# A change to a kernel

A Trainium2 kernel in raw Bass. Each change is traced through the code before it is run; then its result is given, and at the end why.

## The inputs

From the reference program:

~~~python
D_MODEL = 1024
BATCH = 1
SEQ = 512
DEPTH = 2
GRID_W = 64
CTX_LEN = 256
HEAD_DIM = 64
GROUP_W = D_MODEL // 4
A_HEADS = GROUP_W // HEAD_DIM
A_KV = A_HEADS // 2
B_HEADS = GROUP_W // HEAD_DIM
B_KV = B_HEADS // 2
F_CH = 64
F_GROUPS = GROUP_W // F_CH
R_HEADS = GROUP_W // HEAD_DIM
MIX_W = 4 * GROUP_W
Q_BLOCK = 128
WINDOW = 128
RET_CHUNK = 128
ROPE_THETA = 10000.0
FF_DIM = -(-8 * D_MODEL // (3 * 256)) * 256
ALPHA = (2.0 * DEPTH) ** 0.25
BETA = (8.0 * DEPTH) ** -0.25
NORM_EPS = 1e-6
NEG_INF = -1e30
F32 = jnp.float32
SPLITS = (A_HEADS * HEAD_DIM, A_KV * HEAD_DIM, A_KV * HEAD_DIM,
          B_HEADS * HEAD_DIM, B_KV * HEAD_DIM, B_KV * HEAD_DIM,
          F_GROUPS * F_CH,
          GROUP_W, GROUP_W, GROUP_W, GROUP_W)
SPLIT_IDX = tuple(int(i) for i in np.cumsum(SPLITS)[:-1])
IN_W = sum(SPLITS)
kernel_name = 'hybrid_parallel_group_dit_block'
_drawn_inputs = setup_inputs
def setup_inputs(seed: int = 0) -> dict:
    key = jax.random.key(seed)
    ks = jax.random.split(key, 20)
    D = D_MODEL
    def nrm(k, shape, s):
        return jax.random.normal(k, shape, F32) * s
    gamma0 = 1.0 - 2.0 ** (-5.0 - jnp.arange(R_HEADS, dtype=F32))
    decay_logit = jnp.log(gamma0 / (1.0 - gamma0))
    return {
        'x': nrm(ks[0], (BATCH, SEQ, D), 1.0),
        'c': nrm(ks[1], (BATCH, D), 1.0),
        'ctx': nrm(ks[2], (BATCH, CTX_LEN, D), 1.0),
        'c_ctx': nrm(ks[3], (D,), 1.0),
        'w_mod': nrm(ks[4], (DEPTH, D, 6 * D), 0.5 * D ** -0.5),
        'b_mod': nrm(ks[5], (DEPTH, 6 * D), 0.02),
        'w_in': nrm(ks[6], (DEPTH, D, IN_W), D ** -0.5),
        'a_q_norm': 1.0 + nrm(ks[7], (DEPTH, HEAD_DIM), 0.02),
        'a_k_norm': 1.0 + nrm(ks[8], (DEPTH, HEAD_DIM), 0.02),
        'b_sink': nrm(ks[9], (DEPTH, B_HEADS), 0.5),
        'f_mix': nrm(ks[10], (DEPTH, F_GROUPS, F_CH, F_CH), F_CH ** -0.5),
        'r_decay': decay_logit[None, None, :] + nrm(ks[11], (DEPTH, 2, R_HEADS), 0.05),
        'r_gn_w': 1.0 + nrm(ks[12], (DEPTH, GROUP_W), 0.02),
        'w_out': nrm(ks[13], (DEPTH, MIX_W, D), BETA * MIX_W ** -0.5),
        'ln1_w': 1.0 + nrm(ks[14], (DEPTH, D), 0.02),
        'ln1_b': nrm(ks[15], (DEPTH, D), 0.02),
        'w_gate_up': nrm(ks[16], (DEPTH, D, 2 * FF_DIM), D ** -0.5),
        'w_down': nrm(ks[17], (DEPTH, FF_DIM, D), BETA * FF_DIM ** -0.5),
        'ln2_w': 1.0 + nrm(ks[18], (DEPTH, D), 0.02),
        'ln2_b': nrm(ks[19], (DEPTH, D), 0.02),
    }
def setup_inputs(seed=0):
    import zlib
    import numpy as np
    out = dict(_drawn_inputs(seed))
    spreads = {}
    factors = {'ctx': 3.921,
     'c_ctx': 2.954,
     'b_mod': 5.306,
     'a_q_norm': 33.922,
     'a_k_norm': 29.09,
     'b_sink': 25.64,
     'r_gn_w': 51.831}
    for name, (base, spread) in spreads.items():
        noise = np.random.default_rng([zlib.crc32(name.encode()), seed]).standard_normal(out[name].shape)
        drawn = base * np.exp(spread * noise) if base else spread * noise
        out[name] = __import__('jax').numpy.asarray(drawn.astype(out[name].dtype))
    for name, factor in factors.items():
        out[name] = (out[name] * factor).astype(out[name].dtype)
    return out
~~~

## The kernel

This version passes the check below. Parts that the changes do not touch are left out, as marked.

~~~python
from contextlib import ExitStack
import numpy as np
import concourse.bass as bass
from concourse import mybir
ALU = mybir.AluOpType
ACT = mybir.ActivationFunctionType
F32 = mybir.dt.float32
R32 = mybir.dt.float32r
AX = mybir.AxisListType.X
P = 128
D = 1024
DEPTH = 2
CTX, SEQ = 256, 512
TOK = CTX + SEQ
NT = TOK // P
CT = CTX // P
HD = 64
# ... lines 18 to 63 left out
    for half, items in FFN_MODS.items():
# ... lines 65 to 73 left out
def tables():
# ... lines 75 to 93 left out
    ch = np.zeros((P, 2, P))
    for g in range(2):
        s = slice(g * HD, g * HD + HD)
        ch[s, 0, s] = np.cos(a) / np.sqrt(HD)
        ch[s, 1, s] = -np.sin(a) / np.sqrt(HD)
# ... lines 99 to 106 left out
def build(nc, x, c, ctx_in, c_ctx, w_mod, b_mod, w_in, a_q_norm, a_k_norm, b_sink, f_mix, r_decay,
# ... lines 108 to 110 left out
    with stack:
        base = (nc.sbuf_base + 63) // 64 * 64
        at = [base]
# ... lines 114 to 121 left out
        HI_END = at[0]
        act_lo = place("act_lo", [P, KC, TOK], R32)
        LO_END = at[0]
        fill_acc = place("fill_acc", [P, 2, 512], offset=LO_END - 12288)
        g_mat = place("g_mat", [P, 2, 256], offset=LO_END - 4096)
# ... lines 127 to 130 left out
        PR = at[0]
# ... lines 132 to 140 left out
        u_four = place("u_four", [P, 2, TOK], offset=PR + 49152)
        post = place("post", [P, 2, 512], offset=PR + 55296)
        rope_grid = place("rope_grid", [P, 4, 2, HD], offset=PR + 60160)
# ... lines 144 to 151 left out
        v_decay = nc.alloc_sbuf_tensor_at("v_decay", [P, NT, 4, 2, HD], F32, offset=RING_AT)
        q_decay = place("q_decay", [P, 2, 2, TOK], offset=BR)
        state = place("state", [P, 2, 2, 5, HD], offset=PR + 12288)
# ... lines 155 to 162 left out
        four_ab = place("four_ab", [P, NT, 512], offset=HI_END - 12288)
# ... lines 164 to 184 left out
        rope_seq = place("rope_seq", [P, 4, 2, HD])
# ... lines 186 to 188 left out
        qk_w = place("qk_w", [P, 2, HD])
# ... lines 190 to 222 left out
        ps = stack.enter_context(nc.psum_tensor("ps", [P, 8, 512], F32))
        sems = {}
        def sem(*name):
            key = "_".join(str(n) for n in name)
            if key not in sems:
                sems[key] = stack.enter_context(nc.semaphore(key))
            return sems[key]
# ... lines 230 to 236 left out
        col_out, col_read = sem("col_out"), sem("col_read")
        gate_summed, gate_row_ready, gate_out, gate_read = (sem("gate_summed"), sem("gate_row_ready"), sem("gate_out"),
# ... lines 239 to 248 left out
        def token_parts(l):
            return [(0, 384), (384, 384)] if l < DEPTH - 1 else [(CTX, SEQ)]
        def kv_only(l, b, t):
            return l == DEPTH - 1 and b < 2 and t < CT
# ... lines 253 to 274 left out
        GATE_NO = {(l, seg, i): 4 * l + 2 * s + i for l in range(DEPTH) for s, seg in enumerate(("modG", "modC")) for i in range(2)}
        GATE_OUT = {}
        n_out = 0
        for item in sorted(GATE_NO, key=GATE_NO.__getitem__):
            GATE_OUT[item] = n_out
            n_out += streams_of(item)
        def gates_before(m):
            return sum(streams_of(item) for item in GATE_NO if GATE_NO[item] < m)
# ... lines 283 to 305 left out
        def part_place(l, f, gu, r):
            c0 = r * 256 + (0 if l < DEPTH - 1 else CTX)
# ... lines 308 to 321 left out
        def attn_pairs(l):
            pairs = []
            for g in "AB":
                lat, ctx = [(t, b) for t in LAT for b in range(2)], [(t, b) for t in tiles_of(l) if t < CT for b in range(2)]
# ... lines 326 to 331 left out
                for t, b in queries:
                    if t < CT:
# ... lines 334 to 336 left out
                    else:
                        keys = [0, 1] + [k for k in (t - 1, t, t + 1) if CT <= k < NT]
# ... lines 339 to 341 left out
            if i:
                return ps[:, 2 * a:2 * a + 2, :].rearrange("p b n -> p (b n)")
            if l < DEPTH - 1:
                return ps[:, 4 + a, :]
            return ps[:, 4 + 2 * a:6 + 2 * a, :].rearrange("p b n -> p (b n)")
        def probs_slot(m):
            return probs[:, m % 5, :] if m % 5 < 3 else probs_more[:, m % 5 - 3, :]
        def chunks(pair):
            return (2 * len(pair[3]) + 3) // 4
        def chunks_to(l, i, which=(0, 1, 2)):
            return sum(c in which for pair in attn_pairs(l)[:i] for c in range(chunks(pair)))
        def attn_columns(l):
            return {4 * n + 6: item for n, item in enumerate(FILL[:4])} if l == 0 else {}
        def ret_items(l):
            return [(c, lat) for c in range(2) for lat in ((True, False) if l < DEPTH - 1 else (True,))]
        def ret_tiles(lat):
            return LAT if lat else ALL[:CT]
        def ret_score_bank(l, c, lat, a):
            return (0 if lat else 2) + a if l < DEPTH - 1 else 2 + 2 * c + a
        def ret_out_bank(l, c, lat):
            return 4 + 2 * c + (not lat) if l < DEPTH - 1 else 6 * c
        def ret_out(l, c):
            return [(slice(CTX, TOK), ret_out_bank(l, c, True))] + ([(slice(0, CTX), ret_out_bank(l, c, False))] if l < DEPTH - 1 else [])
        def ab_bank(l, n):
            return (0, 6, 4, 5, 0, 6)[n] if l < DEPTH - 1 else (0, 4, 5, 6)[n]
        SCANS = ((0, 1, 2, 3, 4), (1, 0, 5, 4, 3))
        def state_sums(t):
            return ps[:, 1 + t // 2, (t % 2) * 256:(t % 2) * 256 + 256].rearrange("p (c d e) -> p c d e", c=2, d=2)
        FILL = [(0, "modB", i) for i in range(4)] + [(0, "modG", i) for i in range(2)]
        def summed_wait(e, item):
            if item in COL_NO:
                e.wait_ge(col_out, COL_NO[item] + 1)
            else:
                e.wait_ge(gate_summed, GATE_NO[item] + 1)
        def ffn_acc(half, n):
            items = FFN_MODS[half]
            return n % 3 if half == (0, 1) else 0 if items[n][1] != "modC" else 1 + items[n][2]
        def ffn_sum_chunk(half, n):
            last = max(f for f in range(HALF) for _, m, _, part in FFN_WHEN[half][f] if m == n and part == 3)
            return last + (3 if (half, n) == ((0, 0), 0) else 2)
        def ffn_units(half):
            return sum(len(f) for h in FFN_MODS if h <= half for f in FFN_WHEN[h])
        def ffn_units_to(half, n):
            return max(u for f in range(HALF) for u, m, _, _ in FFN_WHEN[half][f] if m == n) + 1
        def norm_cols(key):
            return (key[0], "modB") if key[1] == 1 else (key[0] + 1, "modA")
        def norm_tiles(key):
            return len(tiles_of(key[0]))
# ... lines 390 to 394 left out
        def signals(name, l):
# ... lines 396 to 403 left out
            return {
# ... lines 405 to 412 left out
                "g_done": 1, "g_ready": 1, "ab_done": nt, "ab_ready": nt, "four_done": 4 if need_ctx else 2,
# ... lines 414 to 419 left out
        def need(e, name, l, n):
            before = NORMS[:NORMS.index(l)] if isinstance(l, tuple) else range(l)
            e.wait_ge(sem(name), n + sum(signals(name, k) for k in before))
        block = stack.enter_context(nc.Block())
        @block.sync
        def _(sp):
# ... lines 426 to 432 left out
            def send_paired(u, w):
                unit_release_wait(sp, u - 2)
                src = w.rearrange("(g a b d) c -> a d g b c", g=2, a=2, b=2)
                for a in range(2):
                    for g in range(2):
                        dst = stage[a * HD:(a + 1) * HD, u % 2, g * 1024:(g + 1) * 1024].rearrange("p (b c) -> p b c", b=2)
# ... lines 439 to 441 left out
            def gate_bias(l, seg, i):
                b, m = MOD_BLOCKS[seg][i], GATE_NO[(l, seg, i)]
# ... lines 444 to 460 left out
            for t in range(CT):
# ... lines 462 to 475 left out
            for l, seg in ORDER:
# ... lines 477 to 480 left out
                if seg == "gu1" and l < DEPTH - 1:
                    for i in range(2):
                        gate_bias(l + 1, "modG", i)
                if seg in MOD_BLOCKS:
                    for i, b in enumerate(MOD_BLOCKS[seg]):
                        if seg == "modG":
# ... lines 487 to 515 left out
            for n, t in enumerate(LAT):
                sp.wait_ge(sem("x_ready"), n + 1)
                sp.dma_start(out[0, (t - CT) * P:(t - CT + 1) * P, :], X[:, t, :]).then_inc(sem("out_sent"), 16)
            sp.wait_ge(sem("out_sent"), 16 * len(LAT))
        @block.gpsimd
        def _(pool):
# ... lines 522 to 527 left out
            def attention(l):
                for i, (g, t, b, keys) in enumerate(attn_pairs(l)):
# ... lines 530 to 539 left out
                    if 8 <= i < 8 + NT:
                        nc.gpsimd.tensor_tensor(v_decay[:, i - 8, :, :, :],
                                                v_ret[:, i - 8, :].rearrange("p (h e) -> p h e", h=4).unsqueeze(2).to_broadcast([P, 4, 2, HD]),
                                                zeta[:, :, :].unsqueeze(3).to_broadcast([P, 4, 2, HD]), ALU.mult).then_inc(sem("v_decayed"), 1)
# ... lines 544 to 582 left out
        def _(pe):
# ... lines 584 to 587 left out
            def keep_clock(bank, n):
                for _ in range(n):
                    nc.tensor.matmul(ps[:, bank, 0:P], ident_r[:, :], ident_r[:, :], start=True, stop=True, skip_group_check=True)
            def start_rows(n, bank):
                for h in range(2):
                    i = 2 * (n % 2) + h
                    pe.wait_ge(start_mod_in[i], 16 * (1 + n // 2))
                    for j in range(4):
                        k = 4 * h + j
                        mm = nc.tensor.matmul(ps[32 * j:32 * j + 32, bank, :], c_pairs[:, 2 * k:2 * k + 32],
                                              start_mod[i][:, j * 512:(j + 1) * 512], start=(h == 0), stop=(h == 1),
                                              skip_group_check=True)
                    mm.then_inc(sem("start_mod_used"), 1)
            def start_columns(n, bank):
# ... lines 602 to 622 left out
            def fill_rows(half):
# ... lines 624 to 626 left out
                for k in range(KC):
                    j = k % 4
                    mm = nc.tensor.matmul(ps[32 * j:32 * j + 32, 7, 256:512], c_pairs[:, 2 * k:2 * k + 32],
                                          stage[:, u % 2, k * 256:(k + 1) * 256], start=(k < 4), stop=(k >= 4),
                                          skip_group_check=True)
                mm.then_inc(mod_used, 1)
            def fill_columns(n):
                pe.wait_ge(fill_read, 2 * n + 2)
                for q in range(4):
                    mm = nc.tensor.matmul(ps[:, 1, 488 + 2 * q:490 + 2 * q], fill_acc[:, n % 2, q * P:(q + 1) * P], pick_row[:, :],
                                          start=True, stop=True, skip_group_check=True)
# ... lines 638 to 641 left out
            def gate_sums(item, acc, bank):
                n = streams_of(item)
                for o in range(n):
                    mm = nc.tensor.matmul(ps[0:2, bank, :], pick[:, o, :], acc[:, o, :], start=(o == 0), stop=(o == n - 1))
                mm.then_inc(gate_summed, 1)
            def mod_gates(l, seg, bank):
                for i in range(2):
                    m, n = GATE_NO[(l, seg, i)], GATE_OUT[(l, seg, i)]
                    pe.wait_ge(gate_row_ready, m + 1)
                    pe.wait_ge(bias_row_in[m % 2], 16 * (m // 2 + 1))
                    for o in range(streams_of((l, seg, i))):
                        if n + o >= 2:
                            pe.wait_ge(gate_read, n + o - 1)
                        nc.tensor.matmul(ps[:, bank + (n + o) % 2, :], sel[:, o:o + 1].to_broadcast([3, P]), mod_row[:, m % 2, :],
# ... lines 656 to 748 left out
            def attention(l):
                pairs = attn_pairs(l)
                total = len(pairs)
                rows = [slice(0, HD), slice(HD, P)]
                pe.wait_ge(sem("mask_set"), 1)
                need(pe, "sink_set", l, 1)
                def scores(i):
# ... lines 756 to 759 left out
                    if g == "B":
                        for a in range(2):
                            h = 2 * a + b
                            nc.tensor.matmul(flat[a][:, n:n + 2], ones_r[rows[a], :].to_broadcast([HD, P]),
                                             sink_r[rows[a], h:h + 2], start=True, stop=True, skip_group_check=True)
# ... lines 765 to 772 left out
                    for c0, k0, m in runs:
                        edge = g == "B" and t >= CT
                        masks = [(kk, 0 if kk < t else 1) for kk in range(k0, k0 + m) if edge and kk >= CT and kk != t]
                        for a in range(2):
                            last[a] = nc.tensor.matmul(flat[a][:, c0:c0 + m * P], qk[rows[a], b, t * P:(t + 1) * P],
                                                       qk[rows[a], 2, k0 * P:(k0 + m) * P],
                                                       start=True, stop=not masks, skip_group_check=True)
                        for a in range(2):
                            for j, (kk, which) in enumerate(masks):
                                o = c0 + (kk - k0) * P
                                last[a] = nc.tensor.matmul(flat[a][:, o:o + P], ident_r[:, :], mask_r[:, which, :],
                                                           start=False, stop=(j == len(masks) - 1), skip_group_check=True)
# ... lines 785 to 800 left out
                def values(i):
# ... lines 802 to 813 left out
                    for j, k in enumerate(keys):
                        for a in range(2):
                            mm = nc.tensor.matmul(ps[rows[a], 7, 0:P], v_attn[g][:, k, rows[a]],
                                                  probs_T[i % 2][:, (a * n + j) * P:(a * n + j + 1) * P],
                                                  start=(j == 0), stop=(j == n - 1), skip_group_check=True)
# ... lines 819 to 844 left out
            def key_values(l):
                need(pe, "v_decayed", l, NT)
                for t in ALL:
                    d0, d1 = 1 if t == SCANS[1][2] else 0, 1 if t == LAT[0] else 2
                    for c in range(2):
                        for a in range(2):
                            h, half = 2 * c + a, slice(a * HD, (a + 1) * HD)
                            mm = nc.tensor.matmul(state_sums(t)[half, c, d0:d1, :], k_tok[:, NT - 1 - t, h * HD:(h + 1) * HD],
                                                  v_decay[:, t, h, d0:d1, :], start=True, stop=True, skip_group_check=True)
                mm.then_inc(sem("state_sums"), 1)
            def channel_mix(l):
                need(pe, "mix_in", l, 80)
                for ch in range(2):
                    for w in range(2):
                        mm = nc.tensor.matmul(ps[:, 0, ch * 256 + w * P:ch * 256 + (w + 1) * P], chan[:, w, :], mix_bd[:, ch, :],
                                              start=True, stop=True, skip_group_check=True)
                mm.then_inc(sem("g_done"), 1)
            def fourier(l):
                need_ctx = l < DEPTH - 1
                tiles = tiles_of(l)
                if l == 0:
                    for i in range(2):
                        fill_gates(i)
                need(pe, "g_ready", l, 1)
                if attn_columns(l):
                    pe.wait_ge(col_read, COL_NO[FILL[3]] + 1)
                for n, t in enumerate(tiles):
                    if l == 0 and 2 <= n < 4:
                        pe.wait_ge(gate_row_ready, GATE_NO[(0, "modG", n - 2)] + 1)
# ... lines 874 to 881 stand in the diff
                retention_scores(l, 0)
                if l == DEPTH - 1:
                    retention_scores(l, 1)
                need(pe, "dft_in", l, 16)
                need(pe, "o_lo", l, len(attn_pairs(l)))
                if need_ctx:
                    for ch in range(2):
                        for w in range(2):
                            dst = slice(ch * 256 + 129 * w, ch * 256 + 129 + 127 * w)
                            src = slice(258, SEQ, 2) if w else slice(0, 257, 2)
                            for t in range(CT):
                                o = ch * 256 + w * P
                                mm = nc.tensor.matmul(ps[:, 5, dst], four_ab[:, t, o:o + P], dft[:, t, src],
                                                      start=(t == 0), stop=(t == CT - 1), skip_group_check=True)
                        mm.then_inc(sem("four_done"), 1)
                for ch in range(2):
                    for w in range(2):
                        cols, o = slice(257 * w, 257 + 255 * w), ch * 256 + w * P
                        for t in range(4):
                            mm = nc.tensor.matmul(ps[:, 6 + ch, cols], four_ab[:, CT + t, o:o + P], dft[:, t, cols],
                                                  start=(t == 0), stop=(t == 3), skip_group_check=True)
                    mm.then_inc(sem("four_done"), 1)
            def centred(l, c):
                need(pe, "o_ret_ready", l, c + 1)
                need(pe, "gn_in", l, 48)
                for cols, bank in ret_out(l, c):
                    mm = nc.tensor.matmul(ps[:, bank, 0:cols.stop - cols.start], centre[:, 0, :], o_ret[:, c, cols],
                                          start=True, stop=True)
                mm.then_inc(sem("gn_centred"), 1)
            def spread(l, c):
                need(pe, "gn_x_read", l, c + 1)
                for cols, bank in ret_out(l, c):
                    mm = nc.tensor.matmul(ps[:, bank, 0:cols.stop - cols.start], centre[:, 1, :], gn_sq[c][:, cols],
                                          start=True, stop=True)
                mm.then_inc(sem("gn_var"), 1)
            def retention_scores(l, c):
                for i, (c_, lat) in enumerate(ret_items(l)):
# ... lines 919 to 922 left out
                    for n, t in enumerate(ret_tiles(lat)):
                        cols = slice(t * P, (t + 1) * P)
                        for a in range(2):
                            half = slice(a * HD, (a + 1) * HD)
                            mm = nc.tensor.matmul(ps[:, ret_score_bank(l, c, lat, a), n * P:(n + 1) * P], k_ret[half, c, cols],
                                                  q_ret[half, c, cols], start=True, stop=True, skip_group_check=True)
                            if t == ret_tiles(lat)[-1]:
                                mm.then_inc(sem("ret_b_ready" if a else "ret_a_ready"), 1)
            def retention(l):
                half = [slice(0, HD), slice(HD, P)]
                def outputs(i):
# ... lines 934 to 940 left out
                    bank = ret_out_bank(l, c, lat)
                    for n, t in enumerate(ret_tiles(lat)):
                        cols = slice(n * P, (n + 1) * P)
                        steps = [SCANS[d].index(t) if t in SCANS[d] else 5 for d in range(2)]
                        for d in range(2):
                            for a in range(2):
                                if steps[d] > 0:
                                    nc.tensor.matmul(ps[half[a], bank, cols], state[half[a], d, c, steps[d] - 1, :],
                                                     q_decay[half[a], d, c, t * P:(t + 1) * P], start=(d == 0 or steps[0] == 0),
                                                     stop=False, skip_group_check=True)
                        for a in range(2):
                            h = 2 * c + a
                            mm = nc.tensor.matmul(ps[half[a], bank, cols], v_ret[:, t, h * HD:(h + 1) * HD],
                                                  decayed[c][:, a, cols] if lat else decayed_ctx[:, a, cols],
                                                  start=False, stop=True, skip_group_check=True)
# ... lines 956 to 968 left out
            def mix_out(l):
# ... lines 970 to 977 left out
                for j in range(8):
# ... lines 979 to 1001 left out
                    elif j == 4:
                        need(pe, "gn_sd_ready", l, 2)
                        mod_gates(l, "modG", 6)
# ... lines 1005 to 1027 left out
            def gate_up(l, fh):
                lo_col, width, parts = (0, 384, 2) if l < DEPTH - 1 else (CTX, 512, 1)
# ... lines 1030 to 1032 left out
                def chunk(g, f):
# ... lines 1034 to 1041 left out
                    for j in range(4):
                        pe.wait_ge(w_ready, g + j + 1)
                        for q in range(2):
                            k = 2 * j + q
                            for gu in range(2):
                                w = slice(q * 256 + gu * P, q * 256 + (gu + 1) * P)
                                wh, wl = ring_hi[:, (g + j) % RING, w], ring_lo[:, (g + j) % RING, w]
                                for r in range(parts):
                                    bank = gate_banks(l, fh, f)[gu].start + r
                                    if f == 0 and k == 0 and gu and l < DEPTH - 1:
                                        need(pe, "dn_read", l, len(tiles_of(l)) + bank + 1)
                                    o = ps[:, bank, 0:width]
# ... lines 1054 to 1087 left out
            def down(l, fh):
# ... lines 1089 to 1091 left out
                def sums():
                    for n, item in enumerate(FFN_MODS[(l, fh)]):
                        if item in GATE_NO:
# ... lines 1095 to 1105 left out
                for dh in range(2):
# ... lines 1107 to 1132 left out
                    for j in range(max(by_tile, 1), 3 if p == 3 else HALF):
                        if p == 0 and j == 2:
                            pe.wait_ge(gate_row_ready, GATE_NO[(l, "modC", 1)] + 1)
# ... lines 1136 to 1177 left out
        def _(act):
            a = nc.scalar
            def gate_rows(item, bank):
                m = GATE_NO[item]
# ... lines 1182 to 1184 left out
                a.activation(mod_row[0:2, m % 2, :], ps[0:2, bank, :], ACT.Copy).then_inc(gate_row_ready, 1)
            def mod_gates(l, seg, bank):
                for i, b in enumerate(MOD_BLOCKS[seg]):
                    n = GATE_OUT[(l, seg, i)]
                    for o in range(streams_of((l, seg, i))):
                        act.wait_ge(gate_out, n + o + 1)
                        a.activation(bc[:, o, (b % 2) * 512:(b % 2 + 1) * 512], ps[:, bank + (n + o) % 2, :],
                                     ACT.Copy).then_inc(gate_read, 1)
            def norm_steps(key, tiles):
# ... lines 1194 to 1198 left out
                for step in range(nt + 2):
                    for s, n in ((3, step - 2), (4, step - 2), (2, step - 1), (5, step - 2), (1, step)):
# ... lines 1201 to 1203 left out
                        stream = 0 if t >= CT else 1
# ... lines 1205 to 1207 left out
                        elif s == 2 and not last:
# ... lines 1209 to 1211 left out
                            a.activation(xn[:, n % 2, :], X[:, t, :], ACT.Square, bias=st[:, t, 29:30], scale=-1.0,
                                         accum_out=st[:, t, 30:31]).then_inc(sem("square2"), 1)
                            need(act, "square2", key, n + 1)
                            a.activation(st[:, t, 31:32], st[:, t, 30:31], ACT.Sqrt, bias=eps[:, :],
                                         scale=1.0 / D).then_inc(sem("sd2"), 1)
                        elif s == 3 and not last:
# ... lines 1218 to 1220 left out
                            a.activation(xn[:, n % 2, :], X[:, t, :], ACT.Identity, bias=st[:, t, 33:34],
                                         scale=st[:, t, 32:33]).then_inc(sem("xn_ready"), 1)
                        elif s == 4 and not last:
# ... lines 1224 to 1226 left out
                            for k in range(4 if shared_modulation(key, n) else 0, KC):
                                ins = a.activation(hbuf[:, n % 2, k * P:(k + 1) * P], ps[:, 6 + k // 4, (k % 4) * P:(k % 4 + 1) * P],
                                                   ACT.Identity, bias=mod_col[:, 2 * which, k, stream:stream + 1],
                                                   scale=mod_col[:, 2 * which + 1, k, stream:stream + 1])
                            ins.then_inc(sem("h_ready"), 1)
                        elif s == 5 and not last:
# ... lines 1233 to 1235 left out
                            a.activation(act_hi[:, :, t * P:(t + 1) * P], hbuf[:, n % 2, :].rearrange("p (k t) -> p k t", k=KC),
                                         ACT.Copy).then_inc(sem("h_hi"), 1)
            def project(l):
                tp = [0]
                def read_T(b, n, t):
# ... lines 1241 to 1243 left out
                    if kv_only(l, b, t):
                        ins = a.activation(qk_attn["AB"[b]][:, 2:3, s], src[:, 2:3, :], ACT.Copy, scale=0.125 if b else 1.0)
                    elif b == 0:
                        ins = a.activation(qk_attn["A"][:, :, s], src[:, 0:3, :], ACT.Copy)
                    elif b == 1:
                        a.activation(qk_attn["B"][:, 0:2, s], src[:, 0:2, :], ACT.Copy)
                        ins = a.activation(qk_attn["B"][:, 2:3, s], src[:, 2:3, :], ACT.Copy, scale=0.125)
                    elif b == 2:
                        a.activation(u_four[:, :, s], src[:, 0:2, :], ACT.Copy)
                        ins = a.activation(q_ret[:, :, s], src[:, 2:4, :], ACT.Copy)
                    else:
                        ins = a.activation(k_ret[:, :, s], src[:, 0:2, :], ACT.Copy)
                    ins.then_inc(sem("qk_read"), 1)
                    tp[0] += 1
                for b in range(4):
                    if 0 < b < 4:
                        if b == 1:
                            for n, t in enumerate(ALL):
                                need(act, "ssq_ready", l, n + 1)
                                h0 = 4 if kv_only(l, 0, t) else 0
                                a.activation(rms[:, t, h0:], ssq[:, t, h0:], ACT.Sqrt, bias=eps[:, :], scale=1.0 / HD).then_inc(sem("rms_sd"), 1)
# ... lines 1265 to 1267 left out
                    for n, t in enumerate(tiles):
# ... lines 1269 to 1277 left out
                        if b < 2:
                            a.activation(v_attn["AB"[b]][:, t, :], acc[:, 384:512], ACT.Copy)
                            w = slice(256 if kv_only(l, b, t) else 0, 384)
                            ins = a.activation(pre[:, t, w], acc[:, w], ACT.Copy)
                        elif b == 2:
                            ins = a.activation(pre[:, t, :], acc, ACT.Copy)
                        else:
                            a.activation(v_ret[:, t, :], acc[:, 256:512], ACT.Copy)
                            ins = a.activation(pre[:, t, 0:256], acc[:, 0:256], ACT.Copy)
# ... lines 1287 to 1303 left out
            def attention(l):
# ... lines 1305 to 1323 left out
                def read_T(i, c):
# ... lines 1325 to 1328 left out
                    a.activation(probs_T[i % 2][:, 4 * c * P:(4 * c + n) * P], ps[:, 4 + c, 0:n * P],
                                 ACT.Copy).then_inc(sem("probs_T_act"), 1)
                def out_hi(i):
                    g, t, b, _ = pairs[i]
                    need(act, "values_done", l, i + 1)
                    if l == 0 and i % 2 == 0:
# ... lines 1335 to 1337 left out
                        a.activation(fill_acc[:, n % 2, h * 256:(h + 1) * 256], ps[:, 7, 256:512], ACT.Copy).then_inc(fill_read, 1)
                    a.activation(act_hi[:, 2 * "AB".index(g) + b, t * P:(t + 1) * P], ps[:, 7, 0:P], ACT.Copy).then_inc(sem("o_hi"), 1)
                def loads(s):
# ... lines 1341 to 1344 left out
                    if 5 <= s < 9:
                        g = s - 5
                        r = slice((g % 2) * HD, (g % 2) * HD + HD)
# ... lines 1348 to 1351 left out
                    if s == 6:
                        need(act, "pos_in", l, 16)
                        act.wait_ge(sem("lg_set"), 1)
                        for d in range(2):
                            a.activation(zeta[:, :, d], lg[:, l, d, :], ACT.Exp, scale=pos[:, 256 + d:257 + d])
                        a.activation(chunk_decay[:, :], lg_half[:, l, :, :].rearrange("p d c -> p (d c)"), ACT.Exp,
                                     scale=float(P)).then_inc(sem("zeta_ready"), 1)
                for s in range(total + 3):
# ... lines 1360 to 1362 left out
                        act.dma_start(dft[:, :, :], tab["dft"]).then_inc(sem("dft_in"), 16)
                    if 2 <= s < total + 2:
                        read_T(s - 2, 0)
                    if s < total:
                        probabilities(s, 0)
                        probabilities(s, 1)
                    if 2 <= s < total + 2 and chunks(pairs[s - 2]) > 2:
                        read_T(s - 2, 2)
                    if s >= 3:
                        out_hi(s - 3)
                    if s == total + 1:
                        need(act, "g_done", l, 1)
                        a.activation(g_mat[:, :, :], ps[:, 0, :].rearrange("p (c n) -> p c n", c=2), ACT.Copy).then_inc(sem("g_ready"), 1)
                        for d in range(2):
                            for c in range(2):
                                ins = a.activation(xi[:, d, c, :], pos[:, d * P:(d + 1) * P], ACT.Exp, scale=lg_half[:, l, d, c:c + 1])
                        ins.then_inc(sem("xi_ready"), 1)
            def fourier(l):
                need_ctx = l < DEPTH - 1
                tiles = tiles_of(l)
                need(act, "values_done", l, len(attn_pairs(l)))
                if l == 0:
                    for i in range(2):
                        gate_rows((0, "modG", i), 4 + i)
                for n, t in enumerate(tiles):
                    need(act, "ab_done", l, n + 1)
                    a.activation(four_ab[:, t, :], ps[:, ab_bank(l, n), :], ACT.Copy,
                                 scale=1.0 if t >= CT else (SEQ / CTX) ** 0.5).then_inc(sem("ab_ready"), 1)
                need(act, "o_hi", l, len(attn_pairs(l)))
                need(act, "o_lo", l, len(attn_pairs(l)))
                act.dma_start(centre[:, :, :], tab["centre"]).then_inc(sem("gn_in"), 16)
                need(act, "inner_arg", l, 1)
                a.activation(inner[:, :, :], inner[:, :, :], ACT.Exp).then_inc(sem("inner_exp"), 1)
                if need_ctx:
                    need(act, "four_done", l, 2)
                    a.activation(four_eo[:, :, 0:CTX], ps[:, 5, :].rearrange("p (c n) -> p c n", c=2), ACT.Copy).then_inc(sem("four_copied"), 1)
                for ch in range(2):
                    need(act, "four_done", l, ch + (3 if need_ctx else 1))
                    a.activation(four_eo[:, ch, CTX:TOK], ps[:, 6 + ch, :], ACT.Copy).then_inc(sem("four_copied"), 1)
                need(act, "four_ready", l, 1)
                live = slice(0 if need_ctx else CTX, TOK)
                for ch in range(2):
                    a.activation(act_hi[:, 4 + ch, live], four_y[:, ch, live], ACT.Copy).then_inc(sem("four_hi"), 1)
            def group_norm(l):
                items = ret_items(l)
                live = slice(0 if l < DEPTH - 1 else CTX, TOK)
                def parts(c):
                    return ret_out(l, c)
                def out_copy(c):
                    need(act, "ret_values", l, len(items) // 2 * (c + 1))
                    for cols, bank in parts(c):
                        ins = a.activation(o_ret[:, c, cols], ps[:, bank, 0:cols.stop - cols.start], ACT.Copy, scale=0.125)
                    ins.then_inc(sem("o_ret_ready"), 1)
                def squares(c):
                    need(act, "gn_centred", l, c + 1)
                    for cols, bank in parts(c):
                        a.activation(gn_sq[c][:, cols], ps[:, bank, 0:cols.stop - cols.start], ACT.Square)
                        ins = a.activation(gn_x[c][:, cols], ps[:, bank, 0:cols.stop - cols.start], ACT.Copy)
                    ins.then_inc(sem("gn_x_read"), 1)
                def deviations(c):
                    need(act, "gn_var", l, c + 1)
                    for cols, bank in parts(c):
                        ins = a.activation(gn_sd[c][:, cols], ps[:, bank, 0:cols.stop - cols.start], ACT.Sqrt, bias=eps[:, :])
                    ins.then_inc(sem("gn_sd_ready"), 1)
                def out_hi(c):
                    need(act, "y_ready", l, c + 1)
                    a.activation(act_hi[:, 6 + c, live], gn_x[c][:, live], ACT.Copy).then_inc(sem("y_hi"), 1)
# ... lines 1430 to 1436 left out
                mod_gates(l, "modG", 6)
# ... lines 1438 to 1447 left out
            def hid_high(l, p, j):
                cols = slice(0 if l < DEPTH - 1 else CTX, TOK)
                need(act, "hid_ready", l, p // 2 * HALF + j + 1)
                hid_slot_wait(act, l, p, j)
                a.activation(hid_slot(p, j)[0][:, cols], hid[:, j, cols], ACT.Copy).then_inc(sem("hid_hi"), 1)
            def gate_half(l, fh):
                width, parts = (384, 2) if l < DEPTH - 1 else (512, 1)
                lo_col = 0 if l < DEPTH - 1 else CTX
# ... lines 1456 to 1497 left out
            a.activation(c_pairs[:, 0:2 * KC].rearrange("p (k s) -> p k s", s=2), ps[:, 2, 0:2 * KC].rearrange("p (s k) -> p k s", s=2),
                         ACT.Copy)
            a.activation(c_silu[:, :, :], ps[:, 2, 0:2 * KC].rearrange("p (s k) -> p s k", s=2), ACT.Copy).then_inc(c_ready, 1)
            def start_row_read(n, bank):
# ... lines 1502 to 1504 left out
                a.activation(mod_rows[:, n % 2, :], ps[:, bank, :], ACT.Copy).then_inc(sem("start_rows_ready"), 1)
            def modulate(k):
                cols, s0 = slice(CTX, TOK), slice(0, CTX)
                a.activation(xnT[:, k, cols], xnT[:, k, cols], ACT.Identity, bias=mod_col[:, 0, k, 0:1], scale=mod_col[:, 1, k, 0:1])
                a.activation(xnT[:, k, s0], xnT[:, k, s0], ACT.Identity, bias=mod_col[:, 0, k, 1:2],
                             scale=mod_col[:, 1, k, 1:2]).then_inc(sem("start_h"), 1)
                act.wait_ge(sem("start_h"), k + 1)
                a.activation(act_hi[:, k, :], xnT[:, k, :], ACT.Copy).then_inc(sem("start_hi"), 1)
            act.wait_ge(sem("start_set"), 1)
            for step in range(NT + 2):
                for n in (step, step - 1, step - 2):
# ... lines 1516 to 1521 left out
                    elif n == step - 1:
# ... lines 1523 to 1525 left out
                        a.activation(xn[:, n % 2, :], X[:, t, :], ACT.Identity, bias=st[:, t, 33:34],
                                     scale=st[:, t, 32:33]).then_inc(sem("start_xn"), 1)
                    else:
                        act.wait_ge(sem("start_T"), n + 1)
                        a.activation(xnT[:, 0:4, t * P:(t + 1) * P], ps[:, 4 + 2 * (n % 2), :].rearrange("p (k t) -> p k t", t=P),
                                     ACT.Copy).then_inc(sem("start_raw_a"), 1)
# ... lines 1532 to 1546 left out
            a.activation(lg_raw[:, :, :, :], lg_raw[:, :, :, :], ACT.Exp, scale=-1.0).then_inc(sem("lg_exp"), 1)
            act.wait_ge(sem("lg_exp"), 1)
            a.activation(lg_raw[:, :, :, :], lg_raw[:, :, :, :], ACT.Ln, bias=1.0).then_inc(sem("lg_ln"), 1)
            for l in range(DEPTH):
# ... lines 1551 to 1568 left out
                if l < DEPTH - 1:
                    for i in range(2):
                        gate_rows((l + 1, "modG", i), 6 + i)
# ... lines 1572 to 1575 left out
        def _(dve):
# ... lines 1577 to 1589 left out
            def residual(l, seg, p, n, t, nt, last_slot, half, fresh):
# ... lines 1591 to 1594 left out
                cols = slice(half * 512, half * 512 + 512)
                link(v.tensor_tensor(y, y, bc[:, 0 if t >= CT else 1, cols], ALU.mult))
# ... lines 1597 to 1605 left out
            def norm_steps(key, tiles, first):
# ... lines 1607 to 1615 left out
                def modulate_half(n):
# ... lines 1617 to 1621 left out
                    stream = 0 if tiles[n] >= CT else 1
# ... lines 1623 to 1756 left out
                done(v.tensor_tensor(dst, ps[:, bank, col:col + 4 * n].rearrange("p (k s) -> p k s", s=n), bias, ALU.add), "col_read")
# ... lines 1758 to 1761 left out
            def ffn_terms(half, f):
                for u, n, item, part in FFN_WHEN[half][f]:
                    acc = mod_acc_ffn[:, ffn_acc(half, n), :, :]
                    dve.wait_ge(ffn_mod_in[u % 2], 16 * (u // 2 + 1))
                    if part == 0:
                        for m in range(n):
                            if ffn_acc(half, m) == ffn_acc(half, n):
                                summed_wait(dve, FFN_MODS[half][m])
# ... lines 1770 to 1776 left out
            def attention(l):
# ... lines 1778 to 1798 left out
                def out_low(i):
                    g, t, b, _ = pairs[i]
                    ch, c = 2 * "AB".index(g) + b, slice(t * P, (t + 1) * P)
                    need(dve, "o_hi", l, i + 1)
                    low(act_lo[:, ch, c], ps[:, 7, 0:P], act_hi[:, ch, c]).then_inc(sem("o_lo"), 1)
# ... lines 1804 to 1857 left out
            def retention(l):
# ... lines 1859 to 1883 left out
                if l < DEPTH - 1:
                    decays(1)
                    dve.wait_ge(gate_summed, GATE_NO[(l, "modG", 1)] + 1)
# ... lines 1887 to 1992 left out
            for l in range(DEPTH):
# ... lines 1994 to 1999 left out
                dve.wait_ge(gate_read, gates_done(l, "modG"))
# ... lines 2001 to 2012 left out
                dve.wait_ge(gate_summed, GATE_NO[(l, "modC", 1)] + 1)
                down_low(l, 0)
                up_half(l, 1)
                if l < DEPTH - 1:
                    dve.wait_ge(gate_summed, GATE_NO[(l + 1, "modG", 1)] + 1)
# ... lines 2018 to 2042 left out
~~~

## The check

Each version is built for the chip and then run in the instruction-level simulator with its race detector on. The run must end, and the outputs must be finite and agree with the reference within bounds. A version can fail by a data race, a semaphore race, a deadlock, NaN or inf, wrong values, a read of memory that it has not written, or a refusal by the build. The simulator fills memory that was never written with NaN and refuses most reads of bytes that still belong to an earlier tile.

## Change 1, to the kernel above

~~~diff
--- before.py
+++ after.py
@@ -874,8 +874,12 @@
                     if n >= 4:
                         need(pe, "ab_ready", l, n - 3)
                     for ch in range(2):
-                        mm = nc.tensor.matmul(ps[:, ab_bank(l, n), ch * 256:(ch + 1) * 256], u_four[:, ch, t * P:(t + 1) * P],
-                                              g_mat[:, ch, :], start=True, stop=True)
+                        ab = ps[:, ab_bank(l, n), ch * 256:(ch + 1) * 256].rearrange("p (w n) -> p w n", w=2)
+                        g = g_mat[:, ch, :].rearrange("p (w n) -> p w n", w=2)
+                        for a in range(2):
+                            half = slice(a * HD, (a + 1) * HD)
+                            mm = nc.tensor.matmul(ab[:, :, half], u_four[half, ch, t * P:(t + 1) * P], g[half, :, half],
+                                                  start=True, stop=True, skip_group_check=True)
                     mm.then_inc(sem("ab_done"), 1)
                 need(pe, "ab_ready", l, len(tiles))
                 need(pe, "state_set", l, 1)
~~~

### Trace

1. The diff has one hunk, in the PE `fourier(l)` tile loop.
   - The old form was one matmul per `ch`, with K = 128 rows, M = 128 tokens and N = 256 columns, into `ps[:, ab_bank(l, n), ch*256:(ch+1)*256]`.
   - `ab` is that same PSUM region viewed as [128, 2, 128], and `g` is `g_mat[:, ch, :]` viewed as [128, 2, 128].
   - The new form is two matmuls per `ch`. `a=0` uses partitions 0-63 and `a=1` uses partitions 64-127 of `u_four` and `g_mat`, and each writes `ab[:, :, half]`.
   - `skip_group_check=True` is added. The increment of `ab_done` stays, once per tile.

2. Algebra: is dropping the cross terms valid? `channel_mix` writes `chan[:, w, :]` transposed times `mix_bd[:, ch, :]` into columns `ch*256 + w*128 + ...`. The table sets only `ch[s, 0, s]` and `ch[s, 1, s]` on a zero array, so `chan` is block diagonal in 64-blocks. The fill of `mix_bd` is left out. If it is block diagonal, as its name and the 64-wide `F_CH` groups suggest, `g_mat` is too, and rows of half a feed only columns of half a. The layout w*128 + n matches the `(w n)` rearrange with w=2. On the printed lines the values are right under that condition.

3. Shapes: for l=0, n=0, ch=1, a=1, the output covers columns 256+64..256+127 and 256+192..256+255 of bank 0, on all 128 partitions. The moving operand `g[64:128, :, 64:128]` is [64, 2, 64] and the stationary `u_four[64:128, 1, 0:128]` is [64, 128]. Both start at partition 64, a legal row start, and N = 128 fits one bank. All four (ch, a) pairs together cover 512 columns, so the ACT copy of `ps[:, ab_bank(l, n), :]` reads only written columns.

4. Accumulation bits: every new matmul has `start=True, stop=True`. The `a=1` start clears the bits of the whole bank on the written quadrants, but not the data. The `a=0` sums are complete and no later matmul adds to them, so this suspicion closes on those flags.

5. Semaphore counts: `mm.then_inc(sem("ab_done"), 1)` stays outside the `ch` loop. It attaches to the ch=1, a=1 matmul, so the total is 6 for l=0 and 4 for l=1, as `"ab_done": nt` expects. Matmuls start and complete in program order per the TensorE page, so the last increment also covers the earlier three. The ACT wait `need(act, "ab_done", l, n + 1)` therefore still orders the copy after all of them. Bank reuse at n=4 waits for `ab_ready` n-3 = 1, which is the copy of bank 0 from n=0.

6. Row tiles: may the two halves run together, and where do they write? With K = 64 at partitions 0-63 and then at 64-127, the two matmuls use disjoint row groups of the array, which are row tiles 0 and 64. The Trainium skill's TensorE page says such matmuls overlap, with starts about 4 ns apart. For n=0, ch=0 both target bank 0 and all four quadrants; only the columns differ (0-63 and 128-191 against 64-127 and 192-255). The order is a=0, a=1 (ch=0), a=0, a=1 (ch=1), with no wait between them: three changes of row tile inside one bank per output tile.

7. The PSUM page states that different row tiles may not access one PSUM bank at the same time, and that software must synchronise them. It reports `PSUM_COLLISION` for two TensorE writes from different row tiles into one bank × quadrant at 4 or more fp32 columns. Here each write is 128 columns. Disjoint columns do not help, since the conflict goes by bank × quadrant. Completion in program order does not help either, since the streams overlap in time.

8. Does an existing site show the same pattern safely? `scores` puts `rows[a]` into `flat[a]`, which are different banks. `retention_scores` uses `ret_score_bank(l, c, lat, a)`, which adds `a`. The state matmuls in `outputs` share a bank, but write `ps[half[a], ...]`, so the row tiles meet different quadrants. `values` has K = 128. None of these puts two row tiles on one bank × quadrant, so no printed line closes the suspicion, and the finding of step 7 stands.

9. Remaining places: the following `retention_scores` wait on `ab_ready` for all tiles first. `u_four` and `g_mat` keep their writers and their waits (`g_ready`), and the reads are subsets of the old ones. Nothing more is found there.

10. Ranking: values, counts and shapes hold, given a block-diagonal `mix_bd`. The fault met first is at l=0, n=0, ch=0, where the a=0 and a=1 matmuls write bank 0 from two row tiles with nothing ordering them. It occurs on every schedule. The forecast is a PSUM bank conflict reported as a data race; the remaining doubt is whether the detector tracks row tiles within one engine.

Verdict before the run: it fails with a data race (chance of passing: 23 in 100).

### Result

The version failed with a data race.

~~~text
PsumBankConflict: PSUM bank conflict (core 0): PE WRITE(ps) and the earlier PE WRITE(ps) both use PSUM bank 0, partitions 0-31, and nothing orders them: the earlier instruction is PE instruction #1589 and engine PE is only synchronized with PE instructions through #1578. PSUM collision: two Tensor Engine matmuls from different row tiles (stationary operands at SBUF partitions 0 and 64, tiling mode 64x128) write the same PSUM bank quadrant (partitions 0-127 and 0-127) without ordering. The PE array runs different row tiles of one tiling mode concurrently; on trn2 this is NRT error 1004 (PSUM_COLLISION) at 4 or more fp32 columns per matmul and silently wrong sums at 1-2 columns.
Prior Instruction I-4154 :  PE Matmult wait:S[col_read]>=8 out=[dt.float32@ps_set:[[4096, 128], [128, 2], [1, 64]]] in=[dt.float32@g_mat_53_set:[[512, 64], [128, 2], [1, 64]], dt.float32@u_four_65_set:[[1536, 64], [1, 128]]] start_tensor_calc=True stop_tensor_calc=True tile_size=(64, 128) tile_position=(0, 0) 
Current Instruction I-4155 :  PE Matmult out=[dt.float32@ps_set+64:[[4096, 128], [128, 2], [1, 64]]] in=[dt.float32@g_mat_53_set+32832:[[512, 64], [128, 2], [1, 64]], dt.float32@u_four_65_set+98304:[[1536, 64], [1, 128]]] start_tensor_calc=True stop_tensor_calc=True tile_size=(64, 128) tile_position=(64, 0) 
~~~

## Trying a fix

Steps 6 and 7 found it. I-4154 (`tile_position=(0, 0)`) and I-4155 (`(64, 0)`) are the `a=0` and `a=1` matmuls of `n=0`, `ch=0`, both in bank 0; #1589 follows the last synchronised #1578. A completion wait between the row tiles is needed.

~~~diff
--- before.py
+++ after.py
@@ -411,5 +411,5 @@
                 "o_hi": n_attn, "o_lo": n_attn, "sink_in": 16, "pos_in": 16, "zeta_ready": 1, "v_decayed": NT,
                 "state_sums": 1, "state_set": 1, "xi_ready": 1, "q_decayed": 4, "inner_arg": 1, "inner_exp": 1, "inner_set": 1, "mix_zero": 1, "mix_in": 80, "dft_in": 16, "four_copied": 3 if need_ctx else 2, "four_ready": 1,
-                "g_done": 1, "g_ready": 1, "ab_done": nt, "ab_ready": nt, "four_done": 4 if need_ctx else 2,
+                "g_done": 1, "g_ready": 1, "ab_half": nt, "ab_done": nt, "ab_ready": nt, "four_done": 4 if need_ctx else 2,
                 "four_hi": 2, "four_lo": 2, "gn_in": 48,
                 "ret_a_ready": n_ret, "ret_b_ready": n_ret, "decayed_ready": 2 * n_ret, "ret_values": n_ret,
@@ -874,12 +874,14 @@
                     if n >= 4:
                         need(pe, "ab_ready", l, n - 3)
-                    for ch in range(2):
-                        ab = ps[:, ab_bank(l, n), ch * 256:(ch + 1) * 256].rearrange("p (w n) -> p w n", w=2)
-                        g = g_mat[:, ch, :].rearrange("p (w n) -> p w n", w=2)
-                        for a in range(2):
-                            half = slice(a * HD, (a + 1) * HD)
+                    for a in range(2):
+                        half = slice(a * HD, (a + 1) * HD)
+                        if a:
+                            need(pe, "ab_half", l, n + 1)
+                        for ch in range(2):
+                            ab = ps[:, ab_bank(l, n), ch * 256:(ch + 1) * 256].rearrange("p (w n) -> p w n", w=2)
+                            g = g_mat[:, ch, :].rearrange("p (w n) -> p w n", w=2)
                             mm = nc.tensor.matmul(ab[:, :, half], u_four[half, ch, t * P:(t + 1) * P], g[half, :, half],
                                                   start=True, stop=True, skip_group_check=True)
-                    mm.then_inc(sem("ab_done"), 1)
+                        mm.then_inc(sem("ab_done" if a else "ab_half"), 1)
                 need(pe, "ab_ready", l, len(tiles))
                 need(pe, "state_set", l, 1)
~~~

Both `a=0` matmuls finish before either `a=1` matmul starts; neighbouring tiles use different banks, and the reuse at `n=4` waits for `ab_ready`. `ab_done` keeps its 6 and 4 increments, and `ab_half` gains the same totals, so layer 1 is offset by 6. The remaining risks are one more semaphore against the limit, and values if the left-out fill of `mix_bd` is not block diagonal. Both look unlikely, so a pass is expected. Chance of passing: 88 in 100.

The patched version passed the check.

The patched version passed, which confirms that the wait on `ab_half` orders the row tiles and that the values hold; it was not run on a chip. The patch cures the fault and keeps the half-sized products, but gives up the overlap of the two halves within one token tile. "A completion wait between the row tiles is needed" is too strong: separate banks for the two halves would also serve, as in `retention_scores`.

## Why change 1 failed

The rule comes from the PSUM page and from the message: two row tiles of one tiling mode may not write one bank and quadrant together, and queue order is not enough. The old matmul had K = 128, one full-height tile, so queue order served it. A chip would be harmed as well: each matmul writes 128 fp32 columns, and the page measured error 1004 at 4 or more (this kernel was not run on a chip).

The trace in hindsight. The forecast was right. Steps 6 and 7 decided it, and step 10 picked the pair that failed. Step 2 rested on the left-out fill of `mix_bd`; the patched version uses the same half-sized products and agreed with the reference, so block-diagonal is likely. The doubt in step 10, whether the detector tracks row tiles within one engine, is settled: it does.

To carry over. When a full-height matmul is split along K into row tiles of one tiling mode, such as K = 64 halves at partitions 0 and 64, check that no two of them write the same PSUM bank and quadrant without a completion wait or an explicit drain between them; disjoint columns and TensorE program order do not separate different row tiles of one tiling mode.
